# A change to a kernel

A Trainium2 kernel in raw Bass for eight cores. Each change is traced through the code before it is run; then its result is given, and at the end why.

## The inputs

From the reference program:

~~~python
D_MODEL = 2048
BATCH = 1
SEQ = 8192
DEPTH = 2
MEM_LEN = 256
N_MIXERS = 2
D_FF = 5632
CHUNK = 128
GMLP_WIDTH = 2048
GMLP_GROUPS = 8
GMLP_GROUP_DIM = GMLP_WIDTH // GMLP_GROUPS
CONV_WIDTH = 3
XATTN_HEADS = 4
XATTN_HEAD_DIM = D_MODEL // XATTN_HEADS
RMS_EPS = 1e-6
LN_EPS = 1e-5
kernel_name = "hybrid_gmlp_shortconv_macaron_memxattn"
def setup_inputs(seed: int = 0) -> dict:
    key = jax.random.key(seed)
    ks = iter(jax.random.split(key, 32))
    n_a = (DEPTH + 1) // 2
    n_b = DEPTH // 2
    D, F, E = D_MODEL, D_FF, GMLP_WIDTH
    def w(shape, fan_in):
        return jax.random.normal(next(ks), shape, jnp.float32) * (fan_in ** -0.5)
    def gain(shape):
        return 1.0 + 0.02 * jax.random.normal(next(ks), shape, jnp.float32)
    def bias(shape):
        return 0.02 * jax.random.normal(next(ks), shape, jnp.float32)
    return {
        "x": jax.random.normal(next(ks), (BATCH, SEQ, D), jnp.float32),
        "mem": jax.random.normal(next(ks), (BATCH, MEM_LEN, D), jnp.float32),
        "ffn1_norm": gain((DEPTH, D)),
        "ffn1_w13": w((DEPTH, D, 2 * F), D),
        "ffn1_w2": w((DEPTH, F, D), F),
        "mix_norm": gain((DEPTH, D)),
        "gmlp_w_in": w((n_a, D, 2 * E), D),
        "gmlp_ln_g": gain((n_a, E)),
        "gmlp_ln_b": bias((n_a, E)),
        "gmlp_w_s": w((n_a, GMLP_GROUPS, CHUNK, CHUNK), CHUNK),
        "gmlp_b_s": gain((n_a, GMLP_GROUPS, CHUNK)),
        "gmlp_w_out": w((n_a, E, D), E),
        "conv_w_in": w((n_b, D, 3 * D), D),
        "conv_w": w((n_b, CONV_WIDTH, D), CONV_WIDTH),
        "conv_w_out": w((n_b, D, D), D),
        "xattn_norm": gain((DEPTH, D)),
        "mem_norm": gain((DEPTH, D)),
        "xattn_wq": w((DEPTH, D, D), D),
        "xattn_wkv": w((DEPTH, D, 2 * D), D),
        "xattn_wo": w((DEPTH, D, D), D),
        "ffn2_norm": gain((DEPTH, D)),
        "ffn2_w13": w((DEPTH, D, 2 * F), D),
        "ffn2_w2": w((DEPTH, F, D), F),
        "final_norm": gain((D,)),
    }
~~~

## The kernel

This version passes the check below. Parts that the changes do not touch are left out, as marked.

~~~python
import contextlib
import numpy as np
import concourse.bass as bass
import concourse.mybir as mybir
from concourse.bass_utils import run_bass_kernel_spmd
F32 = mybir.dt.float32
BF16 = mybir.dt.bfloat16
AF = mybir.ActivationFunctionType
ALU = mybir.AluOpType
AX = mybir.AxisListType
D = 2048
KC = 16
HCH = 44
MEM = 256
NCORES = 8
TOWN = 1024
NT = 1026
BL = [(0, 384), (384, 384), (768, 258)]
NB = 3
CHW = [128 * i for i in range(8)] + [NT - 128]
NG, GS = 4, 11
AUX = 22592
SLOTB = 8224
SLOTE = SLOTB // 2
NSLOT = 8
POOLB = AUX + NSLOT * SLOTB
TW = 384
NTS = 5
class Tok:
    __slots__ = ("sem", "val")
    def __init__(self, sem, val):
        self.sem, self.val = sem, val
class Eng:
    def __init__(self, name, sem):
        self.name, self.sem, self.cnt, self.ops, self.seen = name, sem, 0, [], {}
    def wait(self, toks, skip_own=False):
        best = {}
        for t in toks:
            if t is None or (skip_own and t.sem is self.sem):
                continue
            k = id(t.sem)
            if self.seen.get(k, 0) >= t.val:
                continue
            if k not in best or best[k].val < t.val:
                best[k] = t
        for k, t in best.items():
            self.seen[k] = t.val
            self.ops.append(("wait", t.sem, t.val))
    def emit(self, fn, signal=False):
        if signal:
            self.cnt += 1
            self.ops.append(("sig", fn))
            return Tok(self.sem, self.cnt)
        self.ops.append(("op", fn))
        return None
    def replay(self, e):
        for op in self.ops:
            if op[0] == "wait":
                e.wait_ge(op[1], op[2])
            elif op[0] == "op":
                op[1](e)
            elif op[0] == "sig":
                op[1](e).then_inc(self.sem, 1)
            elif op[0] == "dma":
                e.dma_start(out=op[1], in_=op[2]).then_inc(op[3], 16)
class Tracker:
    def __init__(self):
        self.w, self.r, self.birth, self.keys, self.live = {}, {}, {}, {}, []
        self.nreg = 0
    def alloc(self, off, nbytes):
        rid = self.nreg
        self.nreg += 1
        toks, keep = {}, []
        for (o, n, old) in self.live:
            if o < off + nbytes and off < o + n:
                cand = list(self.birth[old])
                for k in self.keys[old]:
                    cand.append(self.w.get(k))
                    cand.extend(self.r.get(k, {}).values())
                for t in cand:
                    if t is not None and (id(t.sem) not in toks or toks[id(t.sem)].val < t.val):
                        toks[id(t.sem)] = t
                if off <= o and o + n <= off + nbytes:
                    continue
            keep.append((o, n, old))
        self.live = keep + [(off, nbytes, rid)]
        self.birth[rid] = list(toks.values())
        self.keys[rid] = set()
        return rid
    def _born(self, k):
        if k[0] in self.keys:
            self.keys[k[0]].add(k)
            return self.birth[k[0]]
        return []
    def deps_read(self, keys):
        out = []
        for k in keys:
            b = self._born(k)
            if k in self.w:
                out.append(self.w[k])
            else:
                out.extend(b)
        return out
    def deps_write(self, keys):
        out = []
        for k in keys:
            b = self._born(k)
            if k in self.w:
                out.append(self.w[k])
            else:
                out.extend(b)
            out.extend(self.r.get(k, {}).values())
        return out
    def did_read(self, keys, tok):
        for k in keys:
            d = self.r.setdefault(k, {})
            cur = d.get(id(tok.sem))
            if cur is None or cur.val < tok.val:
                d[id(tok.sem)] = tok
    def did_write(self, keys, tok):
        for k in keys:
            self.w[k] = tok
            self.r[k] = {}
def build():
    nc = bass.Bass("TRN2", target_bir_lowering=False)
    es = contextlib.ExitStack()
    def din(name, shape):
        return nc.dram_tensor(name, list(shape), F32, kind="ExternalInput").ap()
# ... lines 129 to 151 left out
    out_d = [nc.dram_tensor(f"out_{b}", [128, KC * n], F32, kind="ExternalOutput").ap().rearrange("p (c t) -> p c t", c=KC)
             for b, (_, n) in enumerate(BL)]
    mdr = [nc.dram_tensor(f"mdr_{l}", [4, 128, 4096], BF16, kind="Internal").ap() for l in range(2)]
    vdr = [nc.dram_tensor(f"vdr_{l}", [4, 128, 4096], BF16, kind="Internal").ap() for l in range(2)]
    def sb(name, shape, dt):
        return es.enter_context(nc.sbuf_tensor(name, list(shape), dt))
    X = [sb(f"x{b}_sb", [128, KC, n], F32) for b, (_, n) in enumerate(BL)]
    H = sb("h_sb", [128, KC, NT], BF16)
    P = sb("pool_sb", [128, POOLB // 2], BF16)
    R = sb("r_sb", [128, NT], F32)
    ACC = sb("acc_sb", [128, NT], F32)
    SQ = sb("sq_sb", [128, 2, TW], F32)
    T = sb("t_sb", [128, NTS, TW], F32)
    KT = sb("kt_sb", [128, 4, MEM], BF16)
# ... lines 166 to 168 left out
    gains = sb("gains_sb", [128, 11, 16], F32)
    lngb = sb("lngb_sb", [128, 2, 16], F32)
    cw = sb("cw_sb", [128, 16, 3], F32)
    st = sb("st_sb", [128, 256], F32)
    eps = sb("eps_sb", [128, 2], F32)
    ps = [es.enter_context(nc.psum_tensor(f"ps{i}", [128, 512], F32)) for i in range(8)]
    def pv(off, dt, shape):
        n = int(np.prod(shape))
        size = 2 if dt is BF16 else 4
        assert off % size == 0 and off + n * size <= POOLB
        if dt is BF16:
            ap = P[:, off // 2: off // 2 + n]
        else:
            ap = P[:, off // 2: off // 2 + 2 * n].bitcast(F32)
        if len(shape) == 2:
            ap = ap.rearrange("p (a b) -> p a b", a=shape[0])
        elif len(shape) == 3:
            ap = ap.rearrange("p (a b c) -> p a b c", a=shape[0], b=shape[1])
        return ap
    def sem(name):
        return es.enter_context(nc.semaphore(name))
    PE = Eng("pe", sem("s_pe"))
    ACT = Eng("act", sem("s_act"))
    DVE = Eng("dve", sem("s_dve"))
    POOL = Eng("pool", sem("s_pool"))
    SP = Eng("sp", sem("s_sp"))
    TR = Tracker()
    sem_cnt = {}
    def job(eng, fns, reads=(), writes=()):
        reads, writes = list(reads), list(writes)
        eng.wait(TR.deps_read(reads) + TR.deps_write(writes), skip_own=(eng is PE))
        for fn in fns[:-1]:
            eng.emit(fn)
        tok = eng.emit(fns[-1], signal=True)
        TR.did_read(reads, tok)
        TR.did_write(writes, tok)
        return tok
    def dma(q, out_ap, in_ap, semh, reads=(), writes=()):
        reads, writes = list(reads), list(writes)
        q.wait(TR.deps_read(reads) + TR.deps_write(writes))
        sem_cnt[id(semh)] = sem_cnt.get(id(semh), 0) + 16
        q.ops.append(("dma", out_ap, in_ap, semh))
        tok = Tok(semh, sem_cnt[id(semh)])
        TR.did_read(reads, tok)
        TR.did_write(writes, tok)
        return tok
# ... lines 215 to 217 left out
    def set_ring(order):
        ring["order"], ring["pos"] = list(order), 0
    def slot_off(s):
        return AUX + s * SLOTB if s < NSLOT else (s - NSLOT) * SLOTB
    def next_slot():
        s = ring["order"][ring["pos"] % len(ring["order"])]
        ring["pos"] += 1
        return s
    def load(src, nel, cols):
        s = next_slot()
        rid = TR.alloc(slot_off(s), nel * 2)
        nb = nel // 2048 if nel % 2048 == 0 else 2
        dst = pv(slot_off(s), BF16, [nel])
        dma(POOL, dst.rearrange("p (a b) -> p a b", a=nb), src.rearrange("p (a b) -> p a b", a=nb),
            slot_sems[s], writes=[(rid,)])
        return (rid,), dst.rearrange("p (a b) -> p a b", b=cols)
    bank_next = [0]
    def bank():
        b = bank_next[0]
        bank_next[0] = (b + 1) % 8
        return b
    sq_next = [0]
    t_next = [0]
    def sq_slot():
        s = sq_next[0]
        sq_next[0] = (s + 1) % 2
        return s
    def t_slot():
        s = t_next[0]
        t_next[0] = (s + 1) % NTS
        return s
    def mm(o, l, r, start, stop):
        return lambda e: e.matmul(o, l, r, start=start, stop=stop)
    def pe_task(mms, reads, banks):
        return job(PE, [mm(*m) for m in mms], reads=reads, writes=[("ps", b) for b in banks])
    def act_fn(out, in_, func, **kw):
        return lambda e: e.activation(out=out, in_=in_, func=func, **kw)
    def tt(out, in0, in1, op):
        return lambda e: e.tensor_tensor(out=out, in0=in0, in1=in1, op=op)
    def stt(out, in0, scalar, in1, op0, op1):
        return lambda e: e.scalar_tensor_tensor(out=out, in0=in0, scalar=scalar, in1=in1, op0=op0, op1=op1)
    def ts(out, in0, s1, s2, op0, op1=None):
        if op1 is None:
            return lambda e: e.tensor_scalar(out=out, in0=in0, scalar1=s1, scalar2=None, op0=op0)
        return lambda e: e.tensor_scalar(out=out, in0=in0, scalar1=s1, scalar2=s2, op0=op0, op1=op1)
    def cp(out, in_):
        return lambda e: e.tensor_copy(out=out, in_=in_)
    x_tok = {}
    g_sem = sem("s_gains")
    dma(SP, gains[:, :, :].rearrange("p a b -> p (a b)"), gains_d, g_sem, writes=[("gains",)])
    for b, (t0, n) in enumerate(BL):
        for k in range(4):
            xs = sem(f"s_x{b}_{k}")
# ... lines 271 to 279 left out
    def flush_pend():
        while pend:
            pend.pop(0)()
    def square_add(src, skey, acc, akey, n, first):
        if first:
            job(ACT, [act_fn(acc, src, AF.Square)], reads=[skey], writes=[akey])
            return
        s = sq_slot()
        job(ACT, [act_fn(SQ[:, s, :n], src, AF.Square)], reads=[skey], writes=[("sq", s)])
        pend.append(lambda: job(DVE, [tt(acc, acc, SQ[:, s, :n], ALU.add)],
                                reads=[("sq", s), akey], writes=[akey]))
    def post(d, b, gi, on=None):
        t0, n = BL[b]
        xs = X[b][:, d, :]
        if gi is not None:
            h, g = H[:, d, t0:t0 + n], gains[:, gi, d:d + 1]
            fn = ts(h, xs, g, None, ALU.mult) if on is DVE else act_fn(h, xs, AF.Copy, scale=g)
            job(on or ACT, [fn], reads=[("x", d, b), ("gains",)], writes=[("h", d, b)])
        flush_pend()
        square_add(xs, ("x", d, b), ACC[:, t0:t0 + n], ("acc", b), n, d == 0)
    def split(acc, akey, n):
        s = t_slot()
        v = T[:, s, :].bitcast(BF16)
        hi, lo = v[:, 0:n], v[:, TW:TW + n]
        job(DVE, [cp(hi, acc)], reads=[akey], writes=[("t", s)])
        job(DVE, [tt(lo, acc, hi, ALU.subtract)], reads=[akey, ("t", s)], writes=[("t", s)])
        return ("t", s), hi, lo
    def inv_rms(out, okey, bk, n):
        job(ACT, [act_fn(out, ps[bk][:, :n], AF.Sqrt, bias=eps[:, 0:1], scale=1.0)],
            reads=[("ps", bk), ("eps",)], writes=[okey])
        job(DVE, [lambda e: e.reciprocal(out=out, in_=out)], reads=[okey], writes=[okey])
    RT = st[:, 0:9]
    def split_sums(blocks):
        flush_pend()
        return [(b, split(ACC[:, BL[b][0]:BL[b][0] + BL[b][1]], ("acc", b), BL[b][1])) for b in blocks]
    def wide_stats(parts):
        made = []
        for b, (k, hi, lo) in parts:
            bk, n = bank(), BL[b][1]
            pe_task([(ps[bk][:, :n], onesD[:, :], hi, True, False), (ps[bk][:, :n], onesD[:, :], lo, False, True)],
                    [("onesD",), k], [bk])
            made.append((b, bk, n))
        for b, bk, n in made:
            inv_rms(R[:, BL[b][0]:BL[b][0] + n], ("r", b), bk, n)
    def token_stats(parts):
        bk = bank()
        mms = []
        for ch, w in enumerate(CHW):
            b = min(ch // 3, 2)
            _, hi, lo = parts[b][1]
            o = w - BL[b][0]
            mms.append((ps[bk][:, ch:ch + 1], hi[:, o:o + 128], onesD[:, 0:1], True, False))
            mms.append((ps[bk][:, ch:ch + 1], lo[:, o:o + 128], onesD[:, 0:1], False, True))
        pe_task(mms, [("onesD",)] + [k for _, (k, _, _) in parts], [bk])
        inv_rms(RT, ("rt",), bk, 9)
    def stats(blocks):
        wide_stats(split_sums(blocks))
    def add_to_x(d, b, bk, scale):
        t0, n = BL[b]
        xs = X[b][:, d, :]
        if scale == 1.0:
            fn = tt(xs, ps[bk][:, :n], xs, ALU.add)
        else:
            fn = stt(xs, ps[bk][:, :n], scale, xs, ALU.mult, ALU.add)
        job(DVE, [fn], reads=[("ps", bk), ("x", d, b)], writes=[("x", d, b)])
    def hkeys(b):
        return [("h", kc, b) for kc in range(KC)]
    def proj(W, wk, c0, b, first=True):
        t0, n = BL[b]
        bk = bank()
        pe_task([(ps[bk][:, :n], W[:, kc, c0:c0 + 128], H[:, kc, t0:t0 + n], kc == 0, kc == KC - 1)
                 for kc in range(KC)], [wk] + hkeys(b), [bk])
        return bk
    def times_r(b, bk, rr=None, rkey="r"):
        t0, n = BL[b]
        s = t_slot()
        rr = R if rr is None else rr
        job(DVE, [tt(T[:, s, :n], ps[bk][:, :n], rr[:, t0:t0 + n], ALU.mult)],
            reads=[("ps", bk), (rkey, b)], writes=[("t", s)])
        return s
    def out_proj(w_d, gfn, gkeys, nxt, order):
        set_ring(order)
        for q in range(8):
            wk, W = load(w_d[q], 4096, 256)
            for dd in range(2):
                d = 2 * q + dd
                for b, (t0, n) in enumerate(BL):
                    bk = bank()
                    pe_task([(ps[bk][:, :n], W[:, kc, dd * 128:(dd + 1) * 128], gfn(kc, b), kc == 0, kc == KC - 1)
                             for kc in range(KC)], [wk] + gkeys(b), [bk])
                    add_to_x(d, b, bk, 1.0)
                    post(d, b, nxt)
    def memory_side(l, gmi, s_mn, s_st):
        parts = []
        for i in range(2):
            s = next_slot()
            rid = TR.alloc(slot_off(s), 8192)
            v = pv(slot_off(s), F32, [8, MEM])
            dma(SP, v, memT_d[:, 8 * i:8 * i + 8, :], hslot_sems[s], writes=[(rid,)])
            parts.append(((rid,), v))
        src = [(parts[c // 8][0], parts[c // 8][1][:, c % 8, :]) for c in range(KC)]
        sc = TR.alloc(slot_off(s_st), 4096)
        SC = pv(slot_off(s_st), F32, [4, MEM])
        acc, rr = SC[:, 0, :], SC[:, 1, :]
        hi, lo = (pv(slot_off(s_st) + 2048 + 512 * i, BF16, [MEM]) for i in range(2))
        flush_pend()
        for c in range(KC):
            square_add(src[c][1], src[c][0], acc, (sc, 0), MEM, c == 0)
            flush_pend()
        job(DVE, [cp(hi, acc)], reads=[(sc, 0)], writes=[(sc, 2)])
        job(DVE, [tt(lo, acc, hi, ALU.subtract)], reads=[(sc, 0), (sc, 2)], writes=[(sc, 3)])
        yield
        bk = bank()
        pe_task([(ps[bk][:, :MEM], onesD[:, :], hi, True, False), (ps[bk][:, :MEM], onesD[:, :], lo, False, True)],
# ... lines 394 to 396 left out
        MN = pv(slot_off(s_mn), BF16, [KC, MEM])
# ... lines 398 to 401 left out
        for h in range(4):
            for side in range(2):
# ... lines 404 to 414 left out
                for dh in range(2):
                    wk, W = load((wq_d, wo_d)[side][l][2 * h + dh], 4096, 1024)
                    if side == 0:
                        M = pv(slot_off(s_st), BF16, [KC, MEM])
                        for d2 in range(4):
# ... lines 420 to 422 left out
                            c = dh * 8 + 2 * d2
                            job(ACT, [act_fn(M[:, c:c + 2, :], ps[bk][:, :].rearrange("p (a b) -> p a b", a=2), AF.Copy,
                                             scale=512.0 ** -0.5)], reads=[("ps", bk)], writes=[(stg, dh, d2)])
                    else:
                        M = pv(slot_off(s_st), BF16, [2, D])
                        for d2 in range(4):
                            mc, nb = d2 // 2, d2 % 2
                            bk = bank()
                            pe_task([(ps[bk][:, :], KT[:, jc, mc * 128:(mc + 1) * 128], W[:, jc, nb * 512:(nb + 1) * 512],
                                      jc == 0, jc == 3) for jc in range(4)], [wk] + kk, [bk])
                            c = dh * 1024 + nb * 512
                            job(ACT, [act_fn(M[:, mc, c:c + 512], ps[bk][:, :], AF.Copy)],
                                reads=[("ps", bk)], writes=[(stg, dh, d2)])
                    yield
                dst = (mdr, vdr)[side][l][h]
                dma(SP, dst.rearrange("p (a b) -> p a b", a=2),
                    pv(slot_off(s_st), BF16, [2, 2048]), st_sem,
                    reads=[(stg, dh, d2) for dh in range(2) for d2 in range(4)], writes=[("dr", l, side, h)])
    def ffn(l, f, nxt, first=False, side=None, last=False):
        hid = TR.alloc(0, GS * NT * 2)
        HID = pv(0, BF16, [GS, NT])
        def unit(jl, W, wk, b):
            t0, n = BL[b]
            gb = proj(W, wk, 0, b)
            ub = proj(W, wk, 128, b)
            return gb, ub
        def finish(jl, b, gb, ub):
            t0, n = BL[b]
            s = times_r(b, gb)
            job(ACT, [act_fn(T[:, s, :n], T[:, s, :n], AF.Silu)], reads=[("t", s)], writes=[("t", s)])
            u = times_r(b, ub)
            job(DVE, [tt(HID[:, jl, t0:t0 + n], T[:, s, :n], T[:, u, :n], ALU.mult)],
                reads=[("t", s), ("t", u)], writes=[(hid, jl, b)])
        for g in range(NG):
            j0 = 0
            if g == 0:
                wk, W = load(w13_d[(l, f)][0], 4096, 256)
                if first:
                    POOL.wait([x_tok[(1, 2)]])
                for b in range(NB):
                    if first:
                        for d in range(KC):
                            post(d, b, 0, on=DVE if d % 2 else ACT)
                        gb, ub = unit(0, W, wk, b)
                        stats([b])
                        finish(0, b, gb, ub)
                if not first:
                    parts = split_sums([0, 1, 2])
                    held = [unit(0, W, wk, 0)]
                    wide_stats(parts)
                    for b in range(NB):
                        if b + 1 < NB:
                            held.append(unit(0, W, wk, b + 1))
                        finish(0, b, *held[b])
                j0 = 1
            for jl in range(j0, GS):
                wk, W = load(w13_d[(l, f)][g * GS + jl], 4096, 256)
                gbs = [proj(W, wk, 0, b) for b in range(NB)]
                sl = []
                for b, (t0, n) in enumerate(BL):
                    s = times_r(b, gbs[b])
                    job(ACT, [act_fn(T[:, s, :n], T[:, s, :n], AF.Silu)], reads=[("t", s)], writes=[("t", s)])
                    sl.append(s)
                for b, (t0, n) in enumerate(BL):
                    ub = proj(W, wk, 128, b)
                    u = times_r(b, ub)
                    job(DVE, [tt(HID[:, jl, t0:t0 + n], T[:, sl[b], :n], T[:, u, :n], ALU.mult)],
                        reads=[("t", sl[b]), ("t", u)], writes=[(hid, jl, b)])
                if side is not None and not (g == 0 and jl < 3):
                    next(side, None)
            lastg = g == NG - 1
            def down(W2, wk, dd, d, b):
                t0, n = BL[b]
                bk = bank()
                pe_task([(ps[bk][:, :n], W2[:, hc, dd * 128:(dd + 1) * 128], HID[:, hc, t0:t0 + n], hc == 0, hc == GS - 1)
                         for hc in range(GS)], [wk] + [(hid, hc, b) for hc in range(GS)], [bk])
                add_to_x(d, b, bk, 0.5)
            if lastg and last:
                ws = [load(w2_d[(l, f)][g * 8 + q], GS * 256, 256) for q in range(8)]
                todo = []
                for b in range(NB):
                    for d in range(KC):
                        wk, W2 = ws[d // 2]
                        down(W2, wk, d % 2, d, b)
                        post(d, b, None)
                        job(ACT, [act_fn(X[b][:, d, :], X[b][:, d, :], AF.Copy, scale=gains[:, 10, d:d + 1])],
                            reads=[("x", d, b), ("gains",)], writes=[("x", d, b)])
                        if d == 1 and b > 0:
                            stats([b - 1])
                            todo = final_steps(b - 1)
                        elif d > 1 and todo:
                            todo.pop(0)()
                stats([NB - 1])
                for fn in final_steps(NB - 1):
                    fn()
# ... lines 518 to 529 left out
    def final_steps(b):
        t0, n = BL[b]
        def step(k):
            cs = slice(4 * k, 4 * k + 4)
            xk = [("x", c, b) for c in range(4 * k, 4 * k + 4)]
            job(DVE, [tt(X[b][:, cs, :], X[b][:, cs, :], R[:, t0:t0 + n].unsqueeze(1).to_broadcast([128, 4, n]), ALU.mult)],
                reads=xk + [("r", b)], writes=xk)
            dma(SP, out_d[b][:, cs, :], X[b][:, cs, :], o_sem, reads=xk)
        return [(lambda k=k: step(k)) for k in range(4)]
    def gmlp(nxt):
        CHB = [min(ch // 3, 2) for ch in range(9)]
        vr = TR.alloc(0, 16 * 1152 * 2)
        V = pv(0, BF16, [16, 1152])
        so = slot_off(2)
        cr = TR.alloc(so, 8192)
        C = pv(so, F32, [16, 128])
# ... lines 546 to 553 left out
        dma(SP, TrF, trilT_d, sems[2], writes=[(wr, 2)])
        dma(SP, TrFt, trilTt_d, sems[3], writes=[(wr, 3)])
# ... lines 556 to 559 left out
        S = st[:, 16:160].rearrange("p (c k q) -> p c k q", c=9, k=2)
        mom = st[:, 160:178].rearrange("p (c k) -> p c k", c=9)
        nv, vv, rstd, nmr = (st[:, 178 + 9 * i:187 + 9 * i] for i in range(4))
        def evac_v(q, ch, bk):
            v = V[:, 2 * q:2 * q + 2, ch * 128:(ch + 1) * 128]
            vk = [(vr, 2 * q, ch), (vr, 2 * q + 1, ch)]
            job(ACT, [act_fn(v, ps[bk][:, :256].rearrange("p (a b) -> p a b", a=2), AF.Gelu,
                             scale=RT[:, ch:ch + 1], accum_out=S[:, ch, 0, q:q + 1])],
                reads=[("ps", bk), ("rt",)], writes=vk + [("s", ch, 0, q)])
            s_ = sq_slot()
            job(ACT, [act_fn(SQ[:, s_, :256].rearrange("p (a b) -> p a b", a=2), v, AF.Square,
                             accum_out=S[:, ch, 1, q:q + 1])], reads=vk, writes=[("sq", s_), ("s", ch, 1, q)])
        def layer_norm():
# ... lines 573 to 576 left out
            job(DVE, [tt(nv, nv, mom[:, :, 1], ALU.subtract)], reads=[("mom",), ("nv",)], writes=[("nv",)])
            job(ACT, [act_fn(vv, nv, AF.Sqrt, bias=eps[:, 1:2], scale=-1.0)],
                reads=[("nv",), ("eps",)], writes=[("vv",)])
            job(DVE, [lambda e: e.reciprocal(out=rstd, in_=vv)], reads=[("vv",)], writes=[("rstd",)])
            job(DVE, [stt(nmr, mom[:, :, 0], -1.0, rstd, ALU.mult, ALU.mult)],
                reads=[("mom",), ("rstd",)], writes=[("nmr",)])
            for ch in range(9):
                v = V[:, :, ch * 128:(ch + 1) * 128]
                vk = [(vr, fc, ch) for fc in range(KC)]
                job(DVE, [ts(v, v, rstd[:, ch:ch + 1], nmr[:, ch:ch + 1], ALU.mult, ALU.add)],
                    reads=vk + [("rstd",), ("nmr",)], writes=vk)
        parts = split_sums([0, 1, 2])
        for q in range(8):
            wk, W = load(gv_d[q], 4096, 256)
            held = []
            for ch, w in enumerate(CHW):
                bk = bank()
                pe_task([(ps[bk][:, :256], H[:, kc, w:w + 128], W[:, kc, :], kc == 0, kc == KC - 1) for kc in range(KC)],
                        [wk] + hkeys(CHB[ch]), [bk])
                held.append((ch, bk))
                if q == 0 and ch < 3:
                    if ch < 2:
                        continue
                    token_stats(parts)
                for a in held:
                    evac_v(q, *a)
                held = []
            if q == 0:
                wide_stats(parts)
            if q == 1:
                job(DVE, [tt(WsT[:, g, :], WsF[:, g, :], TrF, ALU.mult) for g in range(8)],
                    reads=[(wr, 0), (wr, 2)], writes=[(wr, 4)])
                job(DVE, [tt(WsTt[:, g, :], WsFt[:, g, :], TrFt, ALU.mult) for g in range(8)],
                    reads=[(wr, 1), (wr, 3)], writes=[(wr, 5)])
            if q == 2:
# ... lines 612 to 622 left out
        def project_u(fc):
            if fc % 2 == 0:
                made["w"] = load(gu_d[fc // 2], 4096, 256)
            wk, W = made["w"]
            made[fc] = [proj(W, wk, (fc % 2) * 128, b) for b in range(NB)]
        project_u(0)
        project_u(1)
        for fc in range(KC):
# ... lines 631 to 638 left out
            for b, (t0, n) in enumerate(BL):
# ... lines 640 to 642 left out
                mms = [(ps[bk][:, i * 128:(i + 1) * 128], V[:, fc, ch * 128:(ch + 1) * 128], WsT[:, g, :], True, True)
                       for i, ch in enumerate(chs)]
                if b == 2:
                    mms.append((ps[bk][:, 256:258], V[:, fc, 1024:1152], WsTt[:, g, :], True, True))
                    chs = chs + [8]
                pe_task(mms, [(wr, 4), (wr, 5)] + [(vr, fc, ch) for ch in chs], [bk])
                s = t_slot()
                m = nch * 128
                fns = [stt(T[:, s, :m].rearrange("p (a b) -> p a b", b=128),
                           ps[bk][:, :m].rearrange("p (a b) -> p a b", b=128), lngb[:, 0, fc:fc + 1],
                           C[:, fc, :].unsqueeze(1).to_broadcast([128, nch, 128]), ALU.mult, ALU.add)]
                if b == 2:
                    fns.append(stt(T[:, s, 256:258], ps[bk][:, 256:258], lngb[:, 0, fc:fc + 1], C[:, fc, 0:2],
                                   ALU.mult, ALU.add))
                job(DVE, fns, reads=[("ps", bk), ("lngb",), (cr, fc)], writes=[("t", s)])
                job(DVE, [tt(V[:, fc, t0:t0 + n], T[:, s, :n], T[:, us[b], :n], ALU.mult)],
                    reads=[("t", s), ("t", us[b])], writes=[(vr, fc, ch) for ch in chs])
        out_proj(go_d, lambda kc, b: V[:, kc, BL[b][0]:BL[b][0] + BL[b][1]],
                 lambda b: [(vr, fc, ch) for fc in range(KC) for ch in ([6, 7, 8] if b == 2 else range(3 * b, 3 * b + 3))],
                 nxt, [4, 5, 6, 7, 2, 3, 2, 3])
    def xattn(l, nxt):
        mk, vk = [], []
        for h in range(4):
            rid = TR.alloc(slot_off(4 + h), 8192)
            dma(SP, pv(slot_off(4 + h), BF16, [2, 2048]), mdr[l][h].rearrange("p (a b) -> p a b", a=2),
                hslot_sems[4 + h], reads=[("dr", l, 0, h)], writes=[(rid,)])
            mk.append((rid,))
        for h in range(4):
            rid = TR.alloc(slot_off(h), 8192)
            dma(SP, pv(slot_off(h), BF16, [2, 2048]), vdr[l][h].rearrange("p (a b) -> p a b", a=2),
                hslot_sems[h], reads=[("dr", l, 1, h)], writes=[(rid,)])
            vk.append((rid,))
        M = pv(slot_off(4), BF16, [4 * SLOTE]).rearrange("p (h k) -> p h k", h=4)[:, :, 0:4096] \
            .rearrange("p h (c m) -> p h c m", c=KC)
        VW = [pv(slot_off(h), BF16, [2, D]) for h in range(4)]
        pt = TR.alloc(0, 8 * NT * 2)
        PT = pv(0, BF16, [8, NT])
        pb = [TR.alloc(8 * NT * 2 + 2048 * i, 2048) for i in range(2)]
        PB = [pv(8 * NT * 2 + 2048 * i, BF16, [1024]) for i in range(2)]
        sm = st[:, 16:48].rearrange("p (i k h) -> p i k h", i=2, k=4)
        def scores(ch):
            w, b = CHW[ch], min(ch // 3, 2)
            bk = [bank(), bank()]
            pe_task([(ps[bk[i]][:, :].rearrange("p (a b) -> p a b", a=2), H[:, kc, w:w + 128], M[:, 2 * i:2 * i + 2, kc, :],
                      kc == 0, kc == KC - 1) for kc in range(KC) for i in range(2)], mk + hkeys(b), bk)
            return bk
        def softmax(ch, bk):
            z = ch % 2
            mx, nb, su, rs = (sm[:, z, k, :] for k in range(4))
            for i in range(2):
                job(DVE, [lambda e, i=i: e.tensor_reduce(out=mx[:, 2 * i:2 * i + 2],
                                                         in_=ps[bk[i]][:, :].rearrange("p (a b) -> p a b", a=2),
                                                         axis=AX.X, op=ALU.max)],
                    reads=[("ps", bk[i])], writes=[("mx", z, i)])
            job(DVE, [ts(nb, mx, RT[:, ch:ch + 1], -1.0, ALU.mult, ALU.mult)],
                reads=[("mx", z, 0), ("mx", z, 1), ("rt",)], writes=[("nb", z)])
            for h in range(4):
                job(ACT, [act_fn(PB[z][:, h * 256:(h + 1) * 256], ps[bk[h // 2]][:, (h % 2) * 256:(h % 2 + 1) * 256],
                                 AF.Exp, scale=RT[:, ch:ch + 1], bias=nb[:, h:h + 1], accum_out=su[:, h:h + 1])],
                    reads=[("ps", bk[h // 2]), ("rt",), ("nb", z)], writes=[(pb[z], h), ("su", z, h)])
            job(DVE, [lambda e: e.reciprocal(out=rs, in_=su)], reads=[("su", z, h) for h in range(4)], writes=[("rs", z)])
            job(DVE, [ts(PB[z][:, h * 256:(h + 1) * 256], PB[z][:, h * 256:(h + 1) * 256], rs[:, h:h + 1], None, ALU.mult)
                      for h in range(4)], reads=[("rs", z)] + [(pb[z], h) for h in range(4)],
                writes=[(pb[z], h) for h in range(4)])
        def turn(ch):
            z, bk = ch % 2, bank()
            pst = ps[bk][:, :].bitcast(BF16)
            job(PE, [(lambda e, k=k: e.transpose(pst[:, k * 128:(k + 1) * 128], PB[z][:, k * 128:(k + 1) * 128], ident[:, :]))
                     for k in range(8)], reads=[("ident",)] + [(pb[z], h) for h in range(4)], writes=[("ps", bk)])
            src = pst.rearrange("p (k t) -> p k t", k=8)
            if ch < 8:
                job(DVE, [cp(PT[:, :, ch * 128:(ch + 1) * 128], src)], reads=[("ps", bk)], writes=[(pt, ch)])
            else:
                job(DVE, [cp(PT[:, :, 1024:1026], src[:, :, 126:128])], reads=[("ps", bk)], writes=[(pt, ch)])
        parts = split_sums([0, 1, 2])
        for ch in range(9):
            bk = scores(ch)
            if ch == 0:
                token_stats(parts)
            softmax(ch, bk)
            if ch > 0:
                turn(ch - 1)
        for b, (t0, n) in enumerate(BL):
            chs = [6, 7, 8] if b == 2 else list(range(3 * b, 3 * b + 3))
            for d in range(KC):
                bk = bank()
                pe_task([(ps[bk][:, :n], VW[k // 2][:, k % 2, d * 128:(d + 1) * 128], PT[:, k, t0:t0 + n], k == 0, k == 7)
                         for k in range(8)], vk + [(pt, ch) for ch in chs], [bk])
                add_to_x(d, b, bk, 1.0)
                post(d, b, nxt)
                if b == 0 and d == 3:
                    turn(8)
    def conv(nxt):
        zr = [TR.alloc(4112 * i, 4112) for i in range(2)]
        Z = [pv(4112 * i, F32, [1028]) for i in range(2)]
        ar = [TR.alloc(8224 + 4104 * i, 4104) for i in range(2)]
        A = [pv(8224 + 4104 * i, F32, [NT]) for i in range(2)]
        gr = TR.alloc(slot_off(0), KC * NT * 2)
        G = pv(slot_off(0), BF16, [KC, NT])
        for i in range(2):
            job(DVE, [lambda e, i=i: e.memset(Z[i][:, 0:2], 0.0)], writes=[(zr[i], "pad")])
        Wb = None
        for fc in range(KC):
            z = fc % 2
            wk, W = load(ccv_d[fc], 4096, 256)
            if fc % 2 == 0:
                wbk, Wb = load(cb_d[fc // 2], 4096, 256)
            parts = split_sums([0, 1, 2]) if fc == 0 else None
            def pair(b):
                return proj(W, wk, 0, b), proj(W, wk, 128, b)
            held = [pair(0)]
            if fc == 0:
                wide_stats(parts)
            for b, (t0, n) in enumerate(BL):
                if b + 1 < NB:
                    held.append(pair(b + 1))
                if fc == 0:
                    job(DVE, [tt(ACC[:, t0:t0 + n], R[:, t0:t0 + n], R[:, t0:t0 + n], ALU.mult)],
                        reads=[("r", b)], writes=[("acc", b)])
                c_, v_ = held[b]
                s = times_r(b, c_, ACC, "acc")
                job(DVE, [tt(Z[z][:, 2 + t0:2 + t0 + n], ps[v_][:, :n], T[:, s, :n], ALU.mult)],
                    reads=[("ps", v_), ("t", s)], writes=[(zr[z], b)])
            zk = [(zr[z], b) for b in range(NB)] + [(zr[z], "pad")]
            job(ACT, [act_fn(A[z], Z[z][:, 2:2 + NT], AF.Copy, scale=cw[:, fc, 2:3])], reads=zk + [("cw",)],
                writes=[(ar[z],)])
            for i in (1, 0):
                job(DVE, [stt(A[z], Z[z][:, i:i + NT], cw[:, fc, i:i + 1], A[z], ALU.mult, ALU.add)],
                    reads=zk + [("cw",), (ar[z],)], writes=[(ar[z],)])
            for b, (t0, n) in enumerate(BL):
                b_ = proj(Wb, wbk, (fc % 2) * 128, b)
                s = times_r(b, b_)
                job(DVE, [tt(G[:, fc, t0:t0 + n], T[:, s, :n], A[z][:, t0:t0 + n], ALU.mult)],
                    reads=[("t", s), (ar[z],)], writes=[(gr, fc, b)])
        out_proj(co_d, lambda kc, b: G[:, kc, BL[b][0]:BL[b][0] + BL[b][1]],
                 lambda b: [(gr, fc, b) for fc in range(KC)], nxt, [4, 5, 6, 7, 8, 9, 8, 9])
    set_ring([0, 1, 2, 3, 4, 5])
    ffn(0, 0, 1, first=True, side=memory_side(0, 3, 6, 7))
    dma(POOL, ident[:, :], ident_d, c_sem[2], writes=[("ident",)])
    set_ring([4, 5, 6, 7])
    gmlp(2)
    xattn(0, 4)
    set_ring([4, 5, 6, 7, 0, 1, 2, 3])
    ffn(0, 1, 5)
    set_ring([0, 1, 2, 3, 4, 5])
# ... lines 788 to 791 left out
    set_ring([4, 5, 6, 7, 0, 1, 2, 3])
    ffn(1, 1, None, last=True)
    SP.ops.append(("wait", o_sem, sem_cnt[id(o_sem)]))
    with nc.Block() as block:
        @block.tensor
        def _(e):
            PE.replay(e)
        @block.scalar
        def _(e):
            ACT.replay(e)
        @block.vector
        def _(e):
            DVE.replay(e)
        @block.gpsimd
        def _(e):
            POOL.replay(e)
        @block.sync
        def _(e):
            SP.replay(e)
    es.close()
    return nc
def _pieces(W, ncols):
    K, C = W.shape
    npc = C // ncols
    return np.ascontiguousarray(W.reshape(K // 128, 128, npc, ncols).transpose(2, 1, 0, 3)).reshape(npc, 128, (K // 128) * ncols)
# ... lines 817 to 850 left out
    gb = np.stack([f(inputs["gmlp_ln_g"])[0], f(inputs["gmlp_ln_b"])[0]], 0)
# ... lines 852 to 871 left out
        xs = np.zeros((NT, D), np.float32)
# ... lines 873 to 876 left out
        for b, (t0, n) in enumerate(BL):
# ... lines 878 to 880 left out
_NC_CACHE = {}
def kernel(**inputs):
    in_maps = _prep(inputs)
    if "nc" not in _NC_CACHE:
        _NC_CACHE["nc"] = build()
    nc = _NC_CACHE["nc"]
    res = run_bass_kernel_spmd(nc, in_maps, core_ids=list(range(NCORES)))
    outs = []
    for r in res.results:
        parts = [np.asarray(r[f"out_{b}"]).reshape(128, KC, n).transpose(2, 1, 0).reshape(n, D) for b, (_, n) in enumerate(BL)]
        outs.append(np.concatenate(parts, axis=0))
    outs = [outs[0]] + [o[2:] for o in outs[1:]]
    return np.concatenate(outs, axis=0)[:NCORES * TOWN].reshape(1, NCORES * TOWN, D).astype(np.float32)
~~~

## The check

Each version is built for the chip and then run in the instruction-level simulator with its race detector on. The run must end, and the outputs must be finite and agree with the reference within bounds. A version can fail by a data race, a semaphore race, a deadlock, NaN or inf, wrong values, a read of memory that it has not written, or a refusal by the build. The simulator fills memory that was never written with NaN and refuses most reads of bytes that still belong to an earlier tile.

## Change 1, to the kernel above

~~~diff
--- before.py
+++ after.py
@@ -248,8 +248,17 @@
         return s
     def mm(o, l, r, start, stop):
         return lambda e: e.matmul(o, l, r, start=start, stop=stop)
-    def pe_task(mms, reads, banks):
-        return job(PE, [mm(*m) for m in mms], reads=reads, writes=[("ps", b) for b in banks])
+    def pe_task(mms, reads, banks, per=None):
+        if per is None:
+            return job(PE, [mm(*m) for m in mms], reads=reads, writes=[("ps", b) for b in banks])
+        writes = [("ps", b) for b in banks]
+        PE.wait(TR.deps_read(reads) + TR.deps_write(writes), skip_own=True)
+        for i, m in enumerate(mms):
+            PE.wait(TR.deps_read(per[i]), skip_own=True)
+            tok = PE.emit(mm(*m), signal=i == len(mms) - 1)
+        TR.did_read(list(reads) + [k for ks in per for k in ks], tok)
+        TR.did_write(writes, tok)
+        return tok
     def act_fn(out, in_, func, **kw):
         return lambda e: e.activation(out=out, in_=in_, func=func, **kw)
     def tt(out, in0, in1, op):
@@ -296,6 +305,8 @@
             fn = ts(h, xs, g, None, ALU.mult) if on is DVE else act_fn(h, xs, AF.Copy, scale=g)
             job(on or ACT, [fn], reads=[("x", d, b), ("gains",)], writes=[("h", d, b)])
         flush_pend()
+        if d == KC - 1 and b > 0:
+            split_block(b - 1)
         square_add(xs, ("x", d, b), ACC[:, t0:t0 + n], ("acc", b), n, d == 0)
     def split(acc, akey, n):
         s = t_slot()
@@ -309,9 +320,15 @@
             reads=[("ps", bk), ("eps",)], writes=[okey])
         job(DVE, [lambda e: e.reciprocal(out=out, in_=out)], reads=[okey], writes=[okey])
     RT = st[:, 0:9]
+    done = {}
+    def split_block(b):
+        if b not in done:
+            done[b] = split(ACC[:, BL[b][0]:BL[b][0] + BL[b][1]], ("acc", b), BL[b][1])
     def split_sums(blocks):
         flush_pend()
-        return [(b, split(ACC[:, BL[b][0]:BL[b][0] + BL[b][1]], ("acc", b), BL[b][1])) for b in blocks]
+        for b in blocks:
+            split_block(b)
+        return [(b, done.pop(b)) for b in blocks]
     def wide_stats(parts):
         made = []
         for b, (k, hi, lo) in parts:
@@ -342,13 +359,11 @@
         else:
             fn = stt(xs, ps[bk][:, :n], scale, xs, ALU.mult, ALU.add)
         job(DVE, [fn], reads=[("ps", bk), ("x", d, b)], writes=[("x", d, b)])
-    def hkeys(b):
-        return [("h", kc, b) for kc in range(KC)]
     def proj(W, wk, c0, b, first=True):
         t0, n = BL[b]
         bk = bank()
         pe_task([(ps[bk][:, :n], W[:, kc, c0:c0 + 128], H[:, kc, t0:t0 + n], kc == 0, kc == KC - 1)
-                 for kc in range(KC)], [wk] + hkeys(b), [bk])
+                 for kc in range(KC)], [wk], [bk], per=[[("h", kc, b)] for kc in range(KC)])
         return bk
     def times_r(b, bk, rr=None, rkey="r"):
         t0, n = BL[b]
@@ -366,11 +381,12 @@
                 for b, (t0, n) in enumerate(BL):
                     bk = bank()
                     pe_task([(ps[bk][:, :n], W[:, kc, dd * 128:(dd + 1) * 128], gfn(kc, b), kc == 0, kc == KC - 1)
-                             for kc in range(KC)], [wk] + gkeys(b), [bk])
+                             for kc in range(KC)], [wk], [bk], per=[gkeys(kc, b) for kc in range(KC)])
                     add_to_x(d, b, bk, 1.0)
                     post(d, b, nxt)
     def memory_side(l, gmi, s_mn, s_st):
         parts = []
+        SP.wait([Tok(PE.sem, PE.cnt)])
         for i in range(2):
             s = next_slot()
             rid = TR.alloc(slot_off(s), 8192)
@@ -438,6 +454,37 @@
                 dma(SP, dst.rearrange("p (a b) -> p a b", a=2),
                     pv(slot_off(s_st), BF16, [2, 2048]), st_sem,
                     reads=[(stg, dh, d2) for dh in range(2) for d2 in range(4)], writes=[("dr", l, side, h)])
+    def first_steps():
+        offs = [slot_off(6), slot_off(7), slot_off(5)]
+        rid = [TR.alloc(o, 4 * TW * 4) for o in offs]
+        for b, (t0, n) in enumerate(BL):
+            A4, Q0, Q1 = (pv(o, F32, [4, n]) for o in offs)
+            late = []
+            for k in range(4):
+                cs = range(4 * k, 4 * k + 4)
+                for d in cs:
+                    h, xs, g = H[:, d, t0:t0 + n], X[b][:, d, :], gains[:, 0, d:d + 1]
+                    if d % 2 == 0:
+                        job(DVE, [ts(h, xs, g, None, ALU.mult)], reads=[("x", d, b), ("gains",)], writes=[("h", d, b)])
+                    else:
+                        job(ACT, [act_fn(h, xs, AF.Copy, scale=g)], reads=[("x", d, b), ("gains",)], writes=[("h", d, b)])
+                q = k % 2
+                o, ok = (A4, (rid[0], b)) if k == 0 else ((Q0, Q1)[q], (rid[1 + q], b, k))
+                for fn in late:
+                    fn()
+                late = []
+                job(ACT, [act_fn(o, X[b][:, 4 * k:4 * k + 4, :], AF.Square)], reads=[("x", d, b) for d in cs], writes=[ok])
+                if k > 0:
+                    late.append(lambda o=o, ok=ok: job(DVE, [tt(A4, A4, o, ALU.add)], reads=[ok, (rid[0], b)],
+                                                       writes=[(rid[0], b)]))
+                if k == 1:
+                    yield None
+            for fn in late:
+                fn()
+            job(DVE, [tt(A4[:, 0:2, :], A4[:, 0:2, :], A4[:, 2:4, :], ALU.add)], reads=[(rid[0], b)], writes=[(rid[0], b)])
+            job(DVE, [tt(ACC[:, t0:t0 + n], A4[:, 0, :], A4[:, 1, :], ALU.add)], reads=[(rid[0], b)], writes=[("acc", b)])
+            yield b
+        yield None
     def ffn(l, f, nxt, first=False, side=None, last=False):
         hid = TR.alloc(0, GS * NT * 2)
         HID = pv(0, BF16, [GS, NT])
@@ -457,15 +504,16 @@
             j0 = 0
             if g == 0:
                 wk, W = load(w13_d[(l, f)][0], 4096, 256)
+                todo = []
                 if first:
-                    POOL.wait([x_tok[(1, 2)]])
-                for b in range(NB):
-                    if first:
-                        for d in range(KC):
-                            post(d, b, 0, on=DVE if d % 2 else ACT)
-                        gb, ub = unit(0, W, wk, b)
-                        stats([b])
-                        finish(0, b, gb, ub)
+                    for step in first_steps():
+                        if step is not None:
+                            held = unit(0, W, wk, step)
+                            stats([step])
+                            todo.append((step, held))
+                        elif todo:
+                            b, held = todo.pop()
+                            finish(0, b, *held)
                 if not first:
                     parts = split_sums([0, 1, 2])
                     held = [unit(0, W, wk, 0)]
@@ -476,6 +524,8 @@
                         finish(0, b, *held[b])
                 j0 = 1
             for jl in range(j0, GS):
+                if first and g == 0 and jl < 3:
+                    POOL.wait([x_tok[((1, 0), (2, 3))[jl - 1]]])
                 wk, W = load(w13_d[(l, f)][g * GS + jl], 4096, 256)
                 gbs = [proj(W, wk, 0, b) for b in range(NB)]
                 sl = []
@@ -495,7 +545,7 @@
                 t0, n = BL[b]
                 bk = bank()
                 pe_task([(ps[bk][:, :n], W2[:, hc, dd * 128:(dd + 1) * 128], HID[:, hc, t0:t0 + n], hc == 0, hc == GS - 1)
-                         for hc in range(GS)], [wk] + [(hid, hc, b) for hc in range(GS)], [bk])
+                         for hc in range(GS)], [wk], [bk], per=[[(hid, hc, b)] for hc in range(GS)])
                 add_to_x(d, b, bk, 0.5)
             if lastg and last:
                 ws = [load(w2_d[(l, f)][g * 8 + q], GS * 256, 256) for q in range(8)]
@@ -592,7 +642,7 @@
             for ch, w in enumerate(CHW):
                 bk = bank()
                 pe_task([(ps[bk][:, :256], H[:, kc, w:w + 128], W[:, kc, :], kc == 0, kc == KC - 1) for kc in range(KC)],
-                        [wk] + hkeys(CHB[ch]), [bk])
+                        [wk], [bk], per=[[("h", kc, CHB[ch])] for kc in range(KC)])
                 held.append((ch, bk))
                 if q == 0 and ch < 3:
                     if ch < 2:
@@ -658,7 +708,7 @@
                 job(DVE, [tt(V[:, fc, t0:t0 + n], T[:, s, :n], T[:, us[b], :n], ALU.mult)],
                     reads=[("t", s), ("t", us[b])], writes=[(vr, fc, ch) for ch in chs])
         out_proj(go_d, lambda kc, b: V[:, kc, BL[b][0]:BL[b][0] + BL[b][1]],
-                 lambda b: [(vr, fc, ch) for fc in range(KC) for ch in ([6, 7, 8] if b == 2 else range(3 * b, 3 * b + 3))],
+                 lambda kc, b: [(vr, kc, ch) for ch in range(3 * b, 3 * b + 3)],
                  nxt, [4, 5, 6, 7, 2, 3, 2, 3])
     def xattn(l, nxt):
         mk, vk = [], []
@@ -677,17 +727,18 @@
         VW = [pv(slot_off(h), BF16, [2, D]) for h in range(4)]
         pt = TR.alloc(0, 8 * NT * 2)
         PT = pv(0, BF16, [8, NT])
-        pb = [TR.alloc(8 * NT * 2 + 2048 * i, 2048) for i in range(2)]
-        PB = [pv(8 * NT * 2 + 2048 * i, BF16, [1024]) for i in range(2)]
-        sm = st[:, 16:48].rearrange("p (i k h) -> p i k h", i=2, k=4)
+        pb = [TR.alloc(8 * NT * 2 + 2048 * i, 2048) for i in range(3)]
+        PB = [pv(8 * NT * 2 + 2048 * i, BF16, [1024]) for i in range(3)]
+        sm = st[:, 16:64].rearrange("p (i k h) -> p i k h", i=3, k=4)
         def scores(ch):
             w, b = CHW[ch], min(ch // 3, 2)
             bk = [bank(), bank()]
             pe_task([(ps[bk[i]][:, :].rearrange("p (a b) -> p a b", a=2), H[:, kc, w:w + 128], M[:, 2 * i:2 * i + 2, kc, :],
-                      kc == 0, kc == KC - 1) for kc in range(KC) for i in range(2)], mk + hkeys(b), bk)
+                      kc == 0, kc == KC - 1) for kc in range(KC) for i in range(2)], mk, bk,
+                    per=[[("h", kc, b)] for kc in range(KC) for i in range(2)])
             return bk
         def softmax(ch, bk):
-            z = ch % 2
+            z = ch % 3
             mx, nb, su, rs = (sm[:, z, k, :] for k in range(4))
             for i in range(2):
                 job(DVE, [lambda e, i=i: e.tensor_reduce(out=mx[:, 2 * i:2 * i + 2],
@@ -705,7 +756,7 @@
                       for h in range(4)], reads=[("rs", z)] + [(pb[z], h) for h in range(4)],
                 writes=[(pb[z], h) for h in range(4)])
         def turn(ch):
-            z, bk = ch % 2, bank()
+            z, bk = ch % 3, bank()
             pst = ps[bk][:, :].bitcast(BF16)
             job(PE, [(lambda e, k=k: e.transpose(pst[:, k * 128:(k + 1) * 128], PB[z][:, k * 128:(k + 1) * 128], ident[:, :]))
                      for k in range(8)], reads=[("ident",)] + [(pb[z], h) for h in range(4)], writes=[("ps", bk)])
@@ -720,8 +771,8 @@
             if ch == 0:
                 token_stats(parts)
             softmax(ch, bk)
-            if ch > 0:
-                turn(ch - 1)
+            if ch > 1:
+                turn(ch - 2)
         for b, (t0, n) in enumerate(BL):
             chs = [6, 7, 8] if b == 2 else list(range(3 * b, 3 * b + 3))
             for d in range(KC):
@@ -730,8 +781,8 @@
                          for k in range(8)], vk + [(pt, ch) for ch in chs], [bk])
                 add_to_x(d, b, bk, 1.0)
                 post(d, b, nxt)
-                if b == 0 and d == 3:
-                    turn(8)
+                if b == 0 and d in (1, 3):
+                    turn(7 + d // 2)
     def conv(nxt):
         zr = [TR.alloc(4112 * i, 4112) for i in range(2)]
         Z = [pv(4112 * i, F32, [1028]) for i in range(2)]
@@ -775,7 +826,7 @@
                 job(DVE, [tt(G[:, fc, t0:t0 + n], T[:, s, :n], A[z][:, t0:t0 + n], ALU.mult)],
                     reads=[("t", s), (ar[z],)], writes=[(gr, fc, b)])
         out_proj(co_d, lambda kc, b: G[:, kc, BL[b][0]:BL[b][0] + BL[b][1]],
-                 lambda b: [(gr, fc, b) for fc in range(KC)], nxt, [4, 5, 6, 7, 8, 9, 8, 9])
+                 lambda kc, b: [(gr, kc, b)], nxt, [4, 5, 6, 7, 8, 9, 8, 9])
     set_ring([0, 1, 2, 3, 4, 5])
     ffn(0, 0, 1, first=True, side=memory_side(0, 3, 6, 7))
     dma(POOL, ident[:, :], ident_d, c_sem[2], writes=[("ident",)])
~~~

### Trace

1. The diff, in order.
   - `pe_task`: new `per` argument; waits are placed in front of single matmuls, with one signal at the end.
   - `post`: at d = 15 and b > 0 it calls `split_block(b - 1)`, which takes a T slot.
   - `done`/`split_block`/`split_sums`: splits are cached per block.
   - `hkeys` removed; `proj`, `out_proj`, `down`, the V projection and `scores` use `per` keys.
   - `memory_side`: SP waits for `Tok(PE.sem, PE.cnt)`.
   - `first_steps`: new generator over slots 6, 7, 5 (A4, Q0, Q1); writes H, A4, Q0, Q1, ACC.
   - `ffn`: consumes the generator; the POOL wait on x tokens moves to jl = 1 and 2.
   - gmlp and conv: `gkeys(kc, b)`.
   - xattn: three PB buffers, `sm` over `st[:, 16:64]`, turn lag of two.
   - conv: as above.

2. `pe_task` with `per`. Can a wait inside a group cover too little? For `proj`, matmul kc reads `H[:, kc, ...]` and waits on `("h", kc, b)`; `wk` and the bank are waited on before the first. The final token is recorded as a read of all keys by `did_read(list(reads) + [...])`. PE completes matmuls in program order (the Trainium skill, TensorE page), so one increment on the last stands for all. Every token waited on was emitted earlier, so no cycle forms.

3. `gkeys`. For b = 2, `range(3 * b, 3 * b + 3)` is 6, 7, 8, the same list as before. Matmul kc reads only `V[:, kc, ...]` or `G[:, kc, ...]`, keyed by kc. `HID[:, hc, ...]` is keyed `(hid, hc, b)`. Both `out_proj` callers have the two-argument lambda. Covered.

4. Cached splits. Is ACC of block b-1 complete when split? In `out_proj` at d = 15, b = 1, `flush_pend()` runs first and emits the pending add of block 0, d = 15; then `split_block(0)`. At b = 2 block 1 follows; `split_sums` flushes and does block 2. In xattn (b outer) block 0 finished long before. Between these and consumption, `add_to_x`, `turn` and `square_add` take no T slot, so three of five slots are held safely. The lines of `ffn` for the non-last down loop are left out.

5. Last ffn. `stats([b - 1])` at d = 1 pops `done[b - 1]`; at d = 15 `split_block(b - 1)` splits it again. That writes a T slot nobody reads, with tracked keys, from intact ACC. Block 2 is split fresh by `stats([2])`. It is only wasted work.

6. xattn buffers. PB ends at 16416 + 3·2048 = 22560, below AUX = 22592. `sm` needs 3·4·4 = 48 columns, 16 to 64. Softmax 3 rewrites PB[0]; `turn(0)` was emitted at ch = 2 and its read is tracked on `(pb[0], h)`. Turns 0 to 6 run in the loop; d = 1 gives `turn(7)`, d = 3 gives `turn(8)`, both before b = 2 reads chunks 6, 7, 8. Do columns 48 to 63 clash with gmlp's S? DVE's `layer_norm` work precedes, and ACT's Exp waits for DVE's later `nb` token, so the write of `su` is ordered after it.

7. SP wait and POOL waits. `PE.cnt` is already emitted, so SP cannot wait for a future increment that depends on it. `((1, 0), (2, 3))[jl - 1]` is indexed with jl = 1, 2 only. The x load lines are left out; these waits only delay DMAs.

8. `first_steps`, space and shapes. Slot 5 starts at 22592 + 5·8224 = 63712, divisible by 4; each buffer takes at most 4·384·4 = 6144 bytes, under 8224. The ring reaches slot 5 at jl = 5, and that `TR.alloc` gathers all keys registered for the rid. Slots 6 and 7 go to `memory_side` later through the same allocation.

9. `first_steps`, block 0 by hand. The squares go:
   - k = 0: ACT writes A4, key `(rid[0], 0)`.
   - k = 1: q = 1, ACT writes Q1, key `(rid[2], 0, 1)`; the add is put in `late`.
   - k = 2: DVE add `A4 += Q1`, reading `(rid[2], 0, 1)`; ACT writes Q0, key `(rid[1], 0, 2)`.
   - k = 3: DVE add of Q0; ACT writes Q1 again, key `(rid[2], 0, 3)`.

   Does the k = 3 square wait for the k = 1 add that reads the same bytes? The key is `((Q0, Q1)[q], (rid[1 + q], b, k))`, so k is part of it. `deps_write` looks up `self.w` and `self.r` under `(rid[2], 0, 3)`, finds neither, and adds only `birth[rid[2]]`, fixed at the alloc before any of this. The DVE reader sits under `(rid[2], 0, 1)` and is never consulted.

10. Does something else order it? ACT's jobs between the two Q1 writes are the H copies for d = 5... precisely: after the k = 1 square come d = 9, 11 copies, the Q0 square, and d = 13, 15 copies. They read `("x", d, 0)`, written by the x loads, and gains; they write fresh `("h", d, 0)` keys. None yields a DVE token. The `yield None` at k = 1 finds `todo` empty for block 0. For block 1 it runs `finish(0, 0, ...)`, whose Silu waits on a DVE `times_r` emitted before the k = 1 add, so the add is still not covered. Waits of ACT on x DMAs say nothing about DVE.

11. Across blocks, is A4 the same problem? Keys `(rid[0], 0)` and `(rid[0], 1)` differ too, but `stats([0])` makes ACT's Sqrt wait for PE, PE for the DVE split, and that split follows all block 0 adds on DVE. Ordered. The gap is only Q1 from k = 1 to k = 3 within each block.

12. Consequence. ACT overwrites Q1 while DVE may not have read it; the engines run independently and synchronise only through semaphores (the Trainium skill, architecture page). The pair is unordered on every schedule, all three blocks, starting with block 0 at the very start of the kernel. Even if the timing gave DVE the lead, no semaphore path exists. Wrong sums are the possible secondary effect; no build refusal or cycle appeared. The forecast is a data race on Q1 in slot 5, between ACT's k = 3 square and DVE's k = 1 add.

Verdict before the run: it fails with a data race (chance of passing: 4 in 100).

### Result

The version failed with a data race.

~~~text
RaceCondition: Single-core race (core 0)
WRITE(pool_sb) without proper synchronization with prior op READ(pool_sb) which is DVE instruction #11, but this WRITE is only synchronized with DVE instructions through #0.
Prior Instruction I-41629 : DVE TensorTensor out=[dt.float32@pool_sb_set+17984:[[22096, 128], [1, 1536]]] in=[dt.float32@pool_sb_set+17984:[[22096, 128], [1, 1536]], dt.float32@pool_sb_set+15928:[[22096, 128], [1, 1536]]] op=AluOpType.add  update:S[s_dve]++1
Current Instruction I-37814 : ACT Activation out=[dt.float32@pool_sb_set+15928:[[22096, 128], [1, 1536]]] in=[dt.float32@x0_sb_set+4608:[[6144, 128], [1, 1536]], 0, 1, 0] func=ActivationFunctionType.Square  update:S[s_act]++1
~~~

## Trying a fix

Step 9 found it. The message's WRITE at word 15928 is Q1, byte 63712 in slot 5, from the k = 3 square (x0 word 4608). DVE #11 is the unconsulted k = 1 add; A4 is word 17984. The repair must give each Q buffer one key for every reuse.

~~~diff
--- before.py
+++ after.py
@@ -470,5 +470,5 @@
                         job(ACT, [act_fn(h, xs, AF.Copy, scale=g)], reads=[("x", d, b), ("gains",)], writes=[("h", d, b)])
                 q = k % 2
-                o, ok = (A4, (rid[0], b)) if k == 0 else ((Q0, Q1)[q], (rid[1 + q], b, k))
+                o, ok = (A4, (rid[0], b)) if k == 0 else ((Q0, Q1)[q], (rid[1 + q],))
                 for fn in late:
                     fn()
~~~

The k = 3 square now finds the k = 1 add's read under the same key and waits for DVE; the next block's squares do likewise. The add is emitted with the k = 2 step, before that wait, so no cycle arises. Space is unchanged, and the later slot allocation still sees the last accesses. A4 remains ordered through stats. The remaining risk is a second fault in left-out lines or in the later phases, which the run never reached. Chance of passing: 85 in 100.

The patched version passed the check.

The run confirms that the changed key closes the race, and the check found no second fault behind it; the patched version was not run on a chip. One key for each Q buffer was enough, but it was not the only repair: a wait of ACT for the token of the k = 1 add, placed before the k = 3 square, would order the pair too. The patch cures the fault with a real wait. It gives up only the unsafe overlap, since the order from one block's adds to the next block's squares already existed through `stats`. A4's key still holds `b` and rests on that path; it passed untouched.

## Why change 1 failed

The rule comes from the code's tracker: `deps_write` looks up `self.w` and `self.r` by exact key, so within one allocation a reader of the same bytes is found only under the same key. Before the change `square_add` named its scratch `("sq", s)`, by slot alone, so each square waited for the slot's last add. The Trainium skill's architecture page calls unsynchronised access a real hazard, so a chip could sum overwritten squares (not run).

The trace in hindsight. The forecast of the trace was right. Step 9 decided it by comparing the two keys of Q1, and step 10 found no other path.

Step 8 has a false detail: "The ring reaches slot 5 at jl = 5". Loads 0 to 3 take slots 0 to 3; `memory_side` starts after jl = 3, and its two `next_slot()` calls take 4 and 5. Its `TR.alloc` still gathers the keys, so the close stands.

The message shows the race in block 0 only; the same gap in blocks 1 and 2 follows from the code. Step 11's path for A4 is in line with the passing run, which left that key alone. Step 4 names left-out down-loop lines, step 6 leans on the partly hidden `layer_norm`, and step 7 on unseen x loads. The patched version keeps those changes, so the check raised nothing there.

To carry over. When a change reuses scratch bytes under a key-based dependency tracker, check that every reuse either has the same key or is ordered after the earlier accesses by another path, as A4 is through `stats`; a loop index in the key hides the earlier reader on another engine from the tracker.
